# A change to a kernel

A Trainium2 kernel in raw Bass. Each change is traced through the code before it is run; then its result is given, and at the end why.

## The inputs

From the reference program:

~~~python
D_MODEL = 1024
BATCH = 1
SEQ = 512
DEPTH = 2
N_MIXERS = 2
EXPAND = 2
D_INNER = EXPAND * D_MODEL
EPS = 1e-6
GLA_HEADS = 4
GLA_KEY_DIM = D_MODEL // 2
GLA_DK = GLA_KEY_DIM // GLA_HEADS
GLA_DV = D_INNER // GLA_HEADS
GLA_GATE_RANK = 16
GLA_GATE_TAU = 16.0
GLA_CHUNK = 64
GLA_IN = 2 * GLA_KEY_DIM + 2 * D_INNER + GLA_GATE_RANK
S5_GROUP = 16
S5_GROUPS = D_INNER // S5_GROUP
S5_STATE = 64
S5_DT_MIN = 1e-3
S5_DT_MAX = 1e-1
S5_IN = 2 * D_INNER
N_GLA = (DEPTH + 1) // 2
N_S5 = DEPTH // 2
DEPTH_2 = 1
N_META = 16
ROPE_THETA = 10000.0
BLOCK_Q = 128
MLA_HEADS = 8
MLA_Q_RANK = 256
MLA_KV_RANK = 128
MLA_NOPE_DIM = 64
MLA_ROPE_DIM = 32
MLA_QK_DIM = MLA_NOPE_DIM + MLA_ROPE_DIM
MLA_V_DIM = 64
DSA_HEADS = 8
DSA_HEAD_DIM = 64
IDX_HEADS = 8
IDX_DIM = 64
TOPK_MAX = 256
MIX_WIDTH = MLA_HEADS * MLA_V_DIM + DSA_HEADS * DSA_HEAD_DIM
C_IN = sum(IN_SIZES)
D_FF_RAW = -(-8 * D_MODEL // 3)
D_FF = -(-D_FF_RAW // 256) * 256
_drawn_inputs = setup_inputs
def setup_inputs(seed=0):
    out = dict(first_inputs(seed))
    for name, value in second_inputs(seed + 1).items():
        if name != "x":
            out[name + "_2"] = value
    return out
def setup_inputs(seed=0):
    import zlib
    import numpy as np
    out = dict(_drawn_inputs(seed))
    spreads = {}
    factors = {'gla_norm': 3.199,
     'gla_head_gain': 5.782,
     's5_norm': 8.0,
     's5_lam_re': 8.0,
     's5_log_dt': 2.708,
     's5_b_re': 3.427,
     's5_b_im': 3.424,
     's5_c_re': 3.442,
     's5_c_im': 3.415,
     's5_b_glu': 8.0,
     'final_norm': 3.691,
     'attn_norm_g_2': 3.568,
     'mla_q_norm_g_2': 8.0,
     'mla_kv_norm_g_2': 8.0,
     'ffn_norm_g_2': 3.735,
     'final_norm_g_2': 2.783}
    for name, (base, spread) in spreads.items():
        noise = np.random.default_rng([zlib.crc32(name.encode()), seed]).standard_normal(out[name].shape)
        drawn = base * np.exp(spread * noise) if base else spread * noise
        out[name] = __import__('jax').numpy.asarray(drawn.astype(out[name].dtype))
    for name, factor in factors.items():
        out[name] = (out[name] * factor).astype(out[name].dtype)
    return out
~~~

## The kernel

This version passes the check below. Parts that the changes do not touch are left out, as marked.

~~~python
import math
from contextlib import ExitStack
import numpy as np
import concourse.bass as bass
from concourse import mybir
F32 = mybir.dt.float32
I32 = mybir.dt.int32
U32 = mybir.dt.uint32
F32R = mybir.dt.float32r
ALU = mybir.AluOpType
ACT = mybir.ActivationFunctionType
AX_X = mybir.AxisListType.X
P = 128
# ... lines 14 to 21 left out
NPAIR = T // P
# ... lines 23 to 37 left out
NM = 16
T2 = T + NM
HALF = T2 // 2
TPAD = 640
WIDE_UNITS = 5 * 4
ACC_AT = (0, 144, 416, 816, 1344)
MH, MQR, MKR, MNOPE, MROPE, MV = 8, 256, 128, 64, 32, 64
MQK = MNOPE + MROPE
DH, DHD = 8, 64
TOPK = 128
# ... lines 48 to 58 left out
R_C, R_S, R_MC, R_MS, R_P, R_MP, C_CB, R_N = 0, 528, 1056, 1584, 2112, 2240, 2368, 2896
# ... lines 60 to 96 left out
        self.t, self.loads, self.slot = t, loads, t % 2
class Plan:
    def __init__(self):
        self.loads, self.tiles, self.last_use, self.value = [], {}, [], []
# ... lines 101 to 117 left out
def build(nc, a, out):
# ... lines 119 to 180 left out
    plan.tile("kk", ld)
# ... lines 182 to 196 left out
        plan.tile("ukn", ld)
    for _ in range(3):
        plan.tile("ukvv", ld)
# ... lines 200 to 205 left out
    tiles = plan.tiles
# ... lines 207 to 227 left out
    with ExitStack() as ctx:
# ... lines 229 to 342 left out
        PB, o = place("PB", [P, 6, TPAD], lo)
# ... lines 344 to 349 left out
        Km, o = place("Km", [P, MH, T2], u2_lo)
# ... lines 351 to 355 left out
        Vm, o = place("Vm", [P, 5, MH * MV], o)
# ... lines 357 to 363 left out
        mx, o = place("mx", [P, 6, 4], o)
        KR, o = place("KR", [P, T2], o)
# ... lines 366 to 380 left out
        CKh, o = place("CKh", [P, TPAD], o, F32R)
        CKl, o = place("CKl", [P, TPAD], o, F32R)
# ... lines 383 to 385 left out
        PT2 = [place("PT20", [P, 2, TPAD], o)[0], place("PT21", [P, 2, TPAD], pvr_off)[0]]
# ... lines 387 to 396 left out
        PS = ctx.enter_context(nc.psum_tensor("PS", [P, 4, 512], F32))
        PA = ctx.enter_context(nc.psum_tensor("PA", [P, 4, 512], F32))
# ... lines 399 to 401 left out
        tile_done = sem("tile_done")
        slot_free = [sem("slot_free0"), sem("slot_free1")]
# ... lines 404 to 440 left out
        def read_out(eng, tile):
            eng.wait_ge(slot_free[tile.slot], tile.t // 2 + 1)
        mt_in, mt_ps, mt_sb, rt_in, pad_zero = sem("mt_in"), sem("mt_ps"), sem("mt_sb"), sem("rt_in"), sem("pad_zero")
        ro_ps, ro_read, roped, kr_copied, pb_zero = sem("ro_ps"), sem("ro_read"), sem("roped"), sem("kr_copied"), sem("pb_zero")
        wi_ps, wi_ready, idx_ps, relu_ready, acc_used = (
            sem("wi_ps"), sem("wi_ready"), sem("idx_ps"), sem("relu_ready"), sem("acc_used"))
        score_ps, reduced, exp_ready, rsum_ready, p_ready = (
            sem("score_ps"), sem("reduced"), sem("exp_ready"), sem("rsum_ready"), sem("p_ready"))
        pT_ps, pT_sb, pv_out_ps, oa_ready = sem("pT_ps"), sem("pT_sb"), sem("pv_out_ps"), sem("oa_ready")
# ... lines 450 to 455 left out
        def keys(i):
            return NM + (i + 1) * P
        def scores(m, head):
            n = keys(PAIRS[m][1])
            if n <= 512:
                return PA[:, 2 * head + m % 2:2 * head + m % 2 + 1, 0:n]
            return PA[:, 2 * head:2 * head + 2, 0:n // 2]
        def split(ap, i):
            n = keys(i)
            return ap.rearrange("p (h n) -> p h n", h=1 if n <= 512 else 2)
        ROTATIONS = [(QI[:, j, :], 0, P, NM, R_C, tiles["qi"][j]) for j in range(4)]
# ... lines 467 to 474 stand in the diff
                 for c0, w in ([(0, keys(i))] if keys(i) <= 400 else [(0, keys(i) // 2), (keys(i) // 2, keys(i) // 2)])
                 for hp in range(4)]
        assert len(INDEX) == WIDE_UNITS
        PAIRS = []
        for i in range(NPAIR):
# ... lines 480 to 485 stand in the diff
        xt_dram = nc.dram_tensor("xt_rest", (D, T), F32, kind="Internal").ap()
        u_dram = nc.dram_tensor("u_by_block", (DI, T), F32, kind="Internal").ap()
        TWO_PI = 6.283185
        def by_block(ap):
            return ap.rearrange("p (n s) -> p s n", s=TB)
        def sn(ap):
            return ap.rearrange("p (s n) -> p s n", s=TB)
        def slot_view(n, shape, at=0, of=None):
            size = int(np.prod(shape))
            v = (ring if of is None else of)[:, n % NSLOT, at:at + size]
            return v.rearrange("p (k m) -> p k m", k=shape[0]) if len(shape) == 2 else v
        def parts_view(n, shape, at=0):
            return slot_view(n, shape, at, ring_hi), slot_view(n, shape, at, ring_lo)
        def both(pair, *index):
            return tuple(x[index] for x in pair)
# ... lines 501 to 543 left out
        def pe_program(pe):
            def weights_in(n):
                low_parts(pe, n)
            def open_tile(tile):
                weights_in(tile.loads[0])
                if tile.t >= 2:
                    pe.wait_ge(slot_free[tile.slot], tile.t // 2)
            def product(dst, w, x, start, stop):
                pe.matmul(dst, w[0], x[0], start=start, stop=False)
                pe.matmul(dst, w[0], x[1], start=False, stop=False)
                return pe.matmul(dst, w[1], x[0], start=False, stop=stop)
            def feature_tile(tile, weights, rhs, nk, width=T, rows=P, split=None, beside=None):
                open_tile(tile)
                for k in range(nk):
                    if split:
                        pe.wait_ge(xlo_ready, SPLITS[split][0] + k + 1)
                    w, x = weights(k), rhs(k)
                    if width == T:
                        m = product(PS[0:rows, 2 * tile.slot, 0:T], w, x, k == 0, k == nk - 1)
                    else:
                        for h in range(2):
                            m = product(PS[0:rows, 2 * tile.slot + h, 0:HALF], w, tuple(y[:, h * HALF:(h + 1) * HALF] for y in x),
                                        k == 0, k == nk - 1)
                    if k == nk - 1:
                        m.then_inc(tile_done, 1)
                    if beside:
                        beside(k)
            def pair_stage(stage, rhs, width=T, split=None, then=None, beside=None, between=None):
                first = tiles[stage][:2] if split else []
                for tile in first:
                    open_tile(tile)
                for k in range(KD if split else 0):
                    pe.wait_ge(xlo_ready, SPLITS[split][0] + k + 1)
                    for i, tile in enumerate(first):
                        w = parts_view(tile.loads[0], (KD, 2 * P))
                        m = product(PS[:, 2 * tile.slot, 0:T], both(w, slice(None), k, slice(i * P, (i + 1) * P)), rhs(k),
                                    k == 0, k == KD - 1)
                        if k == KD - 1:
                            m.then_inc(tile_done, 1)
                    if between:
                        between(k)
                for i, tile in enumerate(tiles[stage]):
                    if i >= len(first):
                        w = parts_view(tile.loads[0], (KD, 2 * P))
                        feature_tile(tile, lambda k: both(w, slice(None), k, slice((i % 2) * P, (i % 2 + 1) * P)), rhs, KD, width,
# ... lines 589 to 592 left out
            def single_stage(stage, rhs, split=None):
                for i, tile in enumerate(tiles[stage]):
                    w = parts_view(tile.loads[0], (KI, P))
                    feature_tile(tile, lambda k: both(w, slice(None), k), rhs, KI, split=split if i == 0 else None)
# ... lines 597 to 599 left out
            def token_stage(stage, x, ntiles, then=None):
                for i, tile in enumerate(tiles[stage]):
                    first = 2 * (i % ((ntiles + 1) // 2))
                    count = min(2, ntiles - first)
                    for j in range(2):
# ... lines 605 to 612 left out
                        else:
                            m.then_inc(tile_done, 1)
# ... lines 615 to 656 left out
            for i, tile in enumerate(first):
                for k in range(KD):
                    m = pe.matmul(PS[:, 2 * tile.slot, 0:T], wl[:, k, i * P:(i + 1) * P], HTh[:, k, :], start=False, stop=k == KD - 1)
                m.then_inc(tile_done, 1)
# ... lines 661 to 703 left out
            for tt in range(NPAIR):
                for h in range(GH):
# ... lines 706 to 712 left out
                    for e in range(4):
                        dst = PA[:, 2 + no % 2, e * P:(e + 1) * P]
# ... lines 715 to 740 left out
            def dense(stage, m, k0, k1):
# ... lines 742 to 755 left out
                if k1 == KD:
                    ins.then_inc(tile_done, 1)
# ... lines 758 to 873 left out
            def fin_rows():
                pe.wait_ge(rstd_ready, NORMS["attn"][1] + 1)
                for of, to in ((2, PA[:, 0:2, :]), (0, PA[:, 2:4, :])):
                    to = to.rearrange("p a b -> p (a b)")
                    for j, w in token_tiles(T2):
                        m = pe.matmul(to[:, j * P:j * P + w], st[0:w, of, j:j + 1].broadcast_to([w, P]),
# ... lines 880 to 882 left out
            def queries(k):
                return both(U2, slice(None), k, slice(NM, T2))
            def keyed(k):
                return both(U2, slice(None), k, slice(0, T2))
            def rotate(n):
                x, lo_row, hi_row, t0, c, tile = ROTATIONS[n]
                read_out(pe, tile)
# ... lines 890 to 893 left out
                width = T2 - t0
                rows = MQK if hi_row == MQK else P
# ... lines 896 to 901 left out
            def index_scores(n):
                i, hp, c0, w = INDEX[n]
                if n == 0:
                    pe.wait_ge(roped, FIRST_QS)
# ... lines 906 to 922 left out
            def ck_rows():
                pe.wait_ge(rstd_ready, NORMS["ck"][1] + 1)
                pe.wait_ge(ro_read, FIRST_QS)
                for name in ("cq", "ckv"):
                    at, width, place_ = CK_PARTS[name]
                    for j, w in token_tiles(width):
                        m = pe.matmul(place_()[:, j * P:j * P + w], rsc[0:w, at + j:at + j + 1].broadcast_to([w, P]),
# ... lines 930 to 938 left out
            w = parts_view(tiles["kk"][0].loads[0], (KD, KRW))
            feature_tile(tiles["kk"][0], lambda k: both(w, slice(None), k, slice(0, KKW)), keyed, KD, T2, KKW)
            rotate(2)
            feature_tile(tiles["ckv"][0], lambda k: both(w, slice(None), k, slice(KKW, KRW)), keyed, KD, T2)
            rotate(3)
            def head_weights(i):
                if i == 0:
                    rotate(4)
                    read_out(pe, tiles["ckv"][0])
                    read_out(pe, tiles["kk"][0])
                    for t in range(NPAIR):
                        m = pe.matmul(PS[:, 3, 384 + 8 * t:384 + 8 * t + 8], KR[MQK:MQK + 8, NM + t * P:NM + (t + 1) * P],
                                      con[MQK:MQK + 8, C_ID + MQK:C_ID + MQK + 8], start=True, stop=True)
# ... lines 952 to 971 left out
            pe.wait_ge(pad_zero, 2)
            def tokens(k, b):
                return U2hf[:, k * T2 + b * P:k * T2 + (b + 1) * P], U2lf[:, k * T2 + b * P:k * T2 + (b + 1) * P]
            token_stage("vs", tokens, 5, then=lambda i, j: rotate(FIRST_QS + 4 + 2 * i + j) if 2 * i + j < 5 else None)
            norm_applied(pe, "ck")
            w = parts_view(tiles["uqr"][0].loads[0], (2, MH * MQK))
            for i, tile in enumerate(tiles["uqr"]):
                feature_tile(tile, lambda k: both(w, slice(None), k, slice(MH * MNOPE + i * P, MH * MNOPE + (i + 1) * P)),
                             lambda k: both((CQh, CQl), slice(None), k), 2)
            for i, tile in enumerate(tiles["uqn"]):
                feature_tile(tile, lambda k: both(w, slice(None), k, slice(i * P, (i + 1) * P)),
# ... lines 983 to 1007 stand in the diff
                    before = p - 1 if keys(i) <= 512 else p
                    if before > 0:
                        pe.wait_ge(reduced, 2 * before)
                n = keys(i)
                for b in range(scores(p, 0).shape[1]):
                    w = n // scores(p, 0).shape[1]
                    ks = slice(b * w, (b + 1) * w)
                    qs = slice(i * P, (i + 1) * P)
                    for h in range(2):
                        r = slice(h * 64, h * 64 + 64)
                        dst = scores(p, h)[:, b, :]
                        if kind == "mla":
                            m = pe.matmul(dst, Qm[0:MQK, 2 * hp + h, qs], Km[0:MQK, 2 * hp + h, ks], start=True, stop=True)
# ... lines 1021 to 1036 stand in the diff
                kind, i, hp = PAIRS[p]
                pe.wait_ge(pT_sb, p + 1)
                if p >= 2:
                    pe.wait_ge(oa_ready, p - 1)
                vals = Vm if kind == "mla" else VS
                for j in range(i + 2):
                    for h in range(2):
# ... lines 1044 to 1050 stand in the diff
                    transposed(p - 2)
                if p >= 3:
                    with_values(p - 3)
            pair_stage("attn_out", lambda k: both((OAh, OAl), slice(None), k), split="oa")
            for i, tile in enumerate(tiles["ffn_up"]):
                open_tile(tile)
                w = parts_view(tile.loads[0], (2 * KD, P))
                for k, b in [(k, b) for k in range(KD) for b in range(2)] if i == 0 else [(k, b) for b in range(2) for k in range(KD)]:
                    if i == b == 0:
                        pe.wait_ge(xlo_ready, SPLITS["ffn"][0] + k + 1)
                    m = product(PS[:, 2 * tile.slot + b, :], both(w, slice(None), b * KD + k), both((U3h, U3l), slice(None), k),
# ... lines 1062 to 1064 left out
                m.then_inc(tile_done, 1)
# ... lines 1066 to 1074 left out
            for i, tile in enumerate(tiles["ffn_down"]):
                for j in range(2):
                    open_tile(tile) if j == 0 else weights_in(tile.loads[1])
                    w = parts_view(tile.loads[j], (11, P))
                    for k in range(11 * j, 11 * j + 11):
                        if i == 0:
                            pe.wait_ge(xlo_ready, SPLITS["h"][0] + k + 1)
                        m = product(PS[:, 2 * tile.slot, :], both(w, slice(None), k - 11 * j), (hfh(k), HFl[:, k, :]),
# ... lines 1083 to 1087 left out
                m.then_inc(tile_done, 1)
# ... lines 1089 to 1093 left out
        def act_program(act):
# ... lines 1095 to 1119 left out
            def output_squares(stage, name, src):
                for i, tile in enumerate(tiles[stage]):
                    split_weights(tile.loads[-1] + 1)
                    if i > 0:
                        read_out(act, tiles[stage][i - 1])
                        square(name, i - 1, src(i - 1), T)
                    act.wait_ge(tile_done, tile.t + 1)
                read_out(act, tiles[stage][-1])
# ... lines 1128 to 1130 left out
            def split_weights(upto):
                while done[0] <= min(upto, len(plan.loads) - 1):
                    n = done[0]
                    done[0] += 1
                    act.wait_ge(landed[n % NSLOT], plan.value[n])
                    act.activation(ring_hi[:, n % NSLOT, 0:plan.size[n]], ring[:, n % NSLOT, 0:plan.size[n]], ACT.Copy)\
                        .then_inc(whi_ready, 1)
            def high(name, i, src, dst):
                if name in VALS:
                    act.wait_ge(val_ready, VALS[name] + i + 1)
                act.activation(dst, src, ACT.Copy).then_inc(xhi_ready, 1)
            def high_normed(name, dst, width=T):
                for i in range(SPLITS[name][1]):
                    high(name, i, sq[:, i % 2, 0:width], dst(i))
            def evac(tile, dst, func=ACT.Copy, rows=P, **kw):
                split_weights(tile.loads[-1] + 1)
                act.wait_ge(tile_done, tile.t + 1)
                return act.activation(dst, PS[0:rows, 2 * tile.slot, 0:T], func, **kw).then_inc(slot_free[tile.slot], 1)
# ... lines 1149 to 1166 left out
            act.activation(pv[:], PA[:, 3, 3 * P:3 * P + PV_N], ACT.Copy).then_inc(pv_sb, 1)
            act.wait_ge(pv_sb, 1)
            def input_tile(k):
                act.wait_ge(xT_ps, k + 1)
                act.activation(XT[:, k, :], x_bank(k), ACT.Copy).then_inc(xT_odd, 1)
            def input_high(k):
                act.wait_ge(*((xT_odd, (k + 1) // 2) if k % 2 else (xT_even, k // 2 + 1)))
                act.activation(HTh[:, k, :], XT[:, k, :], ACT.Copy, scale=pv[:, PV_GLA + k:PV_GLA + k + 1]).then_inc(xhi_ready, 1)
# ... lines 1175 to 1204 left out
            def value(i):
                tile = tiles["gla_v"][i]
                split_weights(tile.loads[-1] + 1)
                act.wait_ge(tile_done, tile.t + 1)
# ... lines 1209 to 1211 left out
                m.then_inc(slot_free[tile.slot], 1)
# ... lines 1213 to 1256 left out
            def output_high(i):
                act.wait_ge(val_ready, VALS["o"] + i + 1)
                act.activation(by_pair(Oh[:, i, :]), O[:, :, i, :], ACT.Copy).then_inc(xhi_ready, 1)
# ... lines 1260 to 1267 left out
            for i in range(2):
                act.activation(PT[:, 4 * i:4 * i + 4, :].rearrange("p a b -> p (a b)"), PS[:, 1 + 2 * i, :], ACT.Copy).then_inc(pt_sb, 1)
# ... lines 1270 to 1273 left out
            for i, tile in enumerate(tiles["gla_out"]):
# ... lines 1275 to 1278 left out
                act.wait_ge(tile_done, tile.t + 1)
# ... lines 1280 to 1293 left out
            def part_tile(m):
                tile = tiles["glu_a"][m]
                n = KI + m
                act.wait_ge(tile_done, tile.t + 1)
                act.wait_ge(z_out[n % 2], 16 * (n // 2))
                act.activation(SZ5[n % 2], PS[:, 2 * tile.slot, :], ACT.Copy).then_inc(slot_free[tile.slot], 1)
# ... lines 1300 to 1305 left out
            def columns(b):
# ... lines 1307 to 1309 left out
                act.activation(CZ[:, b % 2, :], PS[:, 3, 0:2 * P], ACT.Copy).then_inc(cz_sb, 1)
# ... lines 1311 to 1320 left out
            def b_rows(b, h):
# ... lines 1322 to 1324 left out
                act.activation(WB[:, 4 * h:4 * h + 4, :], PS[:, 1, :].rearrange("p (g m) -> p g m", g=4), ACT.Copy).then_inc(wb_sb, 1)
# ... lines 1326 to 1340 left out
            def outputs_of(b):
# ... lines 1342 to 1344 left out
                act.activation(YB.rearrange("p (s g i) -> p s g i", s=TB, g=4), PA[:, 0, :].rearrange("p (g s i) -> p s g i", g=4, s=TB),
                               ACT.Copy).then_inc(y_sb, 1)
# ... lines 1347 to 1361 left out
            for b in range(NBATCH):
# ... lines 1363 to 1376 left out
                if b == GA + 1:
                    act.wait_ge(gelu_done, GA)
                    act.wait_ge(tile_done, tiles["s5_z"][-1].t + 1)
# ... lines 1380 to 1393 left out
            def last_out(m):
                split_weights(tiles["glu_a"][m].loads[0] + 1)
# ... lines 1396 to 1407 left out
            for i, tile in enumerate(tiles["s5_glu"]):
                split_weights(tile.loads[-1] + 1)
                read_out(act, tile)
# ... lines 1411 to 1417 left out
            def fin_parts(i):
                read_out(act, tiles["s5_out"][i])
                act.activation(U2h[:, i, NM:T2], XT[:, i, :], ACT.Copy, scale=g12[:, i:i + 1]).then_inc(xhi_ready, 1)
# ... lines 1421 to 1429 left out
            for i, tile in enumerate(tiles["s5_out"]):
                split_weights(tile.loads[-1] + 1)
                if i > 0:
                    fin_parts(i - 1)
                if i == 4:
                    act.wait_ge(mt_ps, 1)
                    act.activation(Mm[:], PA[:, 2, 0:KD * NM].rearrange("p (k m) -> p k m", k=KD), ACT.Copy).then_inc(mt_sb, 1)
                if i == 6:
                    act.wait_ge(mg_ready, 1)
                    act.activation(U2h[:, :, 0:NM], Mg[:], ACT.Copy).then_inc(mh_ready, 1)
                act.wait_ge(tile_done, tile.t + 1)
# ... lines 1441 to 1450 left out
            def wide(tile, dst, rows=slice(0, P)):
                split_weights(tile.loads[-1] + 1)
                act.wait_ge(tile_done, tile.t + 1)
                act.activation(dst.rearrange("p (h n) -> p h n", h=2), PS[rows, 2 * tile.slot:2 * tile.slot + 2, 0:HALF], ACT.Copy)\
                    .then_inc(slot_free[tile.slot], 1)
            for i, tile in enumerate(tiles["qi"]):
                evac(tile, QI[:, i, :])
            tile = tiles["kk"][0]
            split_weights(tile.loads[-1] + 1)
            act.wait_ge(tile_done, tile.t + 1)
            for h in range(2):
                m = act.activation(KI_[h * 64:h * 64 + 64, :].rearrange("p (h n) -> p h n", h=2),
                                   PS[0:64, 2 * tile.slot:2 * tile.slot + 2, 0:HALF], ACT.Copy)
            m.then_inc(ki_copied, 1)
            split_weights(tiles["cq"][0].loads[-1] + 1)
# ... lines 1466 to 1476 left out
            act.activation(WI[:], PS[:, 3, 384:384 + 8 * NPAIR].rearrange("p (i h) -> p i h", i=NPAIR), ACT.Copy, scale=8 ** -0.5)\
# ... lines 1478 to 1480 left out
            for tile in (*tiles["ckv"], *tiles["cq"]):
                read_out(act, tile)
# ... lines 1483 to 1495 left out
            for i, tile in enumerate(tiles["qs"]):
# ... lines 1497 to 1499 left out
                if i == 1:
                    high_normed("cq", lambda i: CQh[:, i, :])
                    high("ckv", 0, ssq[:, 0:T2], CKh[:, 0:T2])
            for i, tile in enumerate(tiles["ks"]):
                wide(tile, KS[:, i, :])
            for i, tile in enumerate(tiles["vs"]):
                split_weights(tile.loads[-1] + 1)
                act.wait_ge(tile_done, tile.t + 1)
# ... lines 1508 to 1552 stand in the diff
            split_weights(tiles["attn_out"][0].loads[0] + NSLOT - 1)
            def ffn_parts(i):
                read_out(act, tiles["attn_out"][i])
                act.activation(U3h[:, i, :], XT[:, i, :], ACT.Copy, scale=pv[:, PV_FFN + i:PV_FFN + i + 1]).then_inc(xhi_ready, 1)
                square("ffn", i, XT[:, i, :], T)
            for i, tile in enumerate(tiles["attn_out"]):
                split_weights(tile.loads[-1] + 1)
                if i > 0:
                    ffn_parts(i - 1)
                act.wait_ge(tile_done, tile.t + 1)
            ffn_parts(KD - 1)
            split_weights(tiles["ffn_up"][0].loads[-1] + 1)
            std("ffn", T, D)
            for i, tile in enumerate(tiles["ffn_up"]):
                split_weights(tile.loads[-1] + 1)
# ... lines 1568 to 1574 left out
            for i, tile in enumerate(tiles["ffn_down"]):
                split_weights(tile.loads[-1] + 1)
                if i > 0:
                    read_out(act, tiles["ffn_down"][i - 1])
                    square("fin2", i - 1, XT[:, i - 1, :], T)
                if i == 5:
                    act.wait_ge(ot_ps, 4)
                    for tt in range(NPAIR):
                        act.activation(OT[:, tt, 0:T], PA[:, tt, :], ACT.Copy).then_inc(ot_copied, 1)
                act.wait_ge(tile_done, tile.t + 1)
            link(act.activation(warm[:], con[:, C_EPS:C_EPS + 1], ACT.Sqrt))
            read_out(act, tiles["ffn_down"][-1])
# ... lines 1587 to 1591 left out
            for tt in range(NPAIR):
                act.activation(OT[:, tt, 0:T], OT[:, tt, 0:T], ACT.Copy, scale=rsc[:, tt:tt + 1]).then_inc(ot_first, 1)
        def dve_program(dve):
# ... lines 1595 to 1618 left out
            def norm(name, src, dst, gain, width, then=None):
                scales(name, width)
                for i in range(NORMS[name][2]):
                    dve.scalar_tensor_tensor(out=dst(i), in0=src(i), scalar=pv[:, gain + i:gain + i + 1], in1=scale_rows(width),
# ... lines 1623 to 1625 left out
            def norm_split(name, src, hi, lo_, gain, width, r=None):
                r = scale_rows(width) if r is None else r
# ... lines 1628 to 1636 left out
            tt, ts, stt = dve.tensor_tensor, dve.tensor_scalar, dve.scalar_tensor_tensor
# ... lines 1638 to 1671 left out
            dve.wait_ge(tile_done, tile.t + 1)
            tt(R16[:], PS[:, 2 * tile.slot, 0:T], rs1[:], ALU.mult).then_inc(slot_free[tile.slot], 1)
# ... lines 1674 to 1799 left out
            def gate(i):
                tile = tiles["gla_z"][i]
                dve.wait_ge(tile_done, tile.t + 1)
                tt(SZ[:, i % 2, :], PS[:, 2 * tile.slot, :], rs1[:], ALU.mult).then_inc(slot_free[tile.slot], 1)
# ... lines 1804 to 1845 left out
            for i, tile in enumerate(tiles["gla_out"]):
# ... lines 1847 to 1855 left out
                dve.wait_ge(tile_done, tile.t + 1)
                dve.tensor_tensor(XT[:, i, :], XT[:, i, :], PS[:, 2 * tile.slot, :], ALU.add).then_inc(slot_free[tile.slot], 1)
# ... lines 1858 to 1920 left out
            def scaled(stage, m):
                tile = tiles[stage][m]
                dve.wait_ge(tile_done, tile.t + 1)
                if stage == "s5_z" and m >= 2:
                    dve.wait_ge(z_out[m % 2], 16 * (m // 2))
                tt(U[:, m, :] if stage == "s5_u" else SZ5[m % 2], PS[:, 2 * tile.slot, :], rs5[:], ALU.mult)\
                    .then_inc(slot_free[tile.slot], 1)
# ... lines 1928 to 1970 left out
            for i, tile in enumerate(tiles["s5_glu"]):
# ... lines 1972 to 1982 left out
                dve.wait_ge(tile_done, tile.t + 1)
# ... lines 1984 to 1986 left out
                tt(sq[:, i % 2, 0:T], PS[:, 2 * tile.slot, :], SZ5[i % 2], ALU.add).then_inc(slot_free[tile.slot], 1)
# ... lines 1988 to 1995 left out
            dve.memset(U2hf[:, KD * T2:U2W].bitcast(F32), 0.0).then_inc(pad_zero, 1)
            dve.memset(U2lf[:, KD * T2:U2W].bitcast(F32), 0.0).then_inc(pad_zero, 1)
# ... lines 1998 to 2015 left out
            for i, tile in enumerate(tiles["s5_out"]):
                dve.wait_ge(tile_done, tile.t + 1)
                tt(by_block(XT[:, i, :]), by_block(XT[:, i, :]), sn(PS[:, 2 * tile.slot, :]), ALU.add).then_inc(slot_free[tile.slot], 1)
# ... lines 2019 to 2021 left out
                if i == 5:
                    dve.wait_ge(mt_sb, 1)
                    tt(Mg[:], Mm[:], pv[:, PV_ATT:PV_ATT + KD].unsqueeze(2).broadcast_to([P, KD, NM]), ALU.mult).then_inc(mg_ready, 1)
# ... lines 2025 to 2034 left out
            dve.memset(CKh[:, T2:TPAD].bitcast(F32), 0.0).then_inc(pad_zero, 1)
            dve.memset(CKl[:, T2:TPAD].bitcast(F32), 0.0).then_inc(pad_zero, 1)
# ... lines 2037 to 2056 left out
            def scaled_out(tile, dst, rows=slice(0, P)):
                dve.wait_ge(tile_done, tile.t + 1)
                tt(halves(dst, 2), PS[rows, 2 * tile.slot:2 * tile.slot + 2, 0:HALF], halves(cs[rows, :], 2), ALU.mult)\
                    .then_inc(slot_free[tile.slot], 1)
            def latent_queries(i):
                tile = tiles["cq"][i]
                dve.wait_ge(tile_done, tile.t + 1)
                tt(CQ[:, i, :], PS[:, 2 * tile.slot, 0:T], cs[:, NM:T2], ALU.mult).then_inc(slot_free[tile.slot], 1)
            def rotate(n):
                x, lo_row, hi_row, t0, c, tile = ROTATIONS[n]
                width = T2 - t0
# ... lines 2068 to 2070 left out
                tt(halves(ro[r, n % 2, 0:width], 2), PA[r, 2 * (n % 2):2 * (n % 2) + 2, 0:width // 2],
                   halves(rt[r, sin + t0:sin + T2], 2), ALU.mult).then_inc(ro_read, 1)
                link(tt(x[r, :], x[r, :], rt[r, c + t0:c + T2], ALU.mult))
                dve.wait_ge(ro_read, n + 1)
                if n < FIRST_QR:
                    tt(x[r, :], x[r, :], ro[r, n % 2, 0:width], ALU.add).then_inc(roped, 1)
                else:
                    for j in range(4):
                        q = slice(j * MROPE, (j + 1) * MROPE)
                        ins = tt(Qm[MNOPE:MQK, 4 * (n - FIRST_QR) + j, :], x[q, :], ro[q, n % 2, 0:width], ALU.add)
                    ins.then_inc(roped, 1)
# ... lines 2082 to 2084 left out
            link(dve.memset(KR[0:64, :], 0.0))
            scaled_out(tiles["kk"][0], KR[64:KKW, :], slice(64, KKW))
# ... lines 2087 to 2093 left out
            def causal(i):
                return rt[:, C_CB + T2 - keys(i):C_CB + T2]
            def summed_up(n):
# ... lines 2097 to 2099 left out
                for h in range(2):
                    of, weight = RL[:, n % 2, h, 0:w], WI[:, i, 2 * hp + h:2 * hp + h + 1]
                    if hp == h == 0:
                        link(ts(here, of, weight, None, ALU.mult))
                    else:
                        ins = stt(out=here, in0=of, scalar=weight, in1=here, op0=ALU.mult, op1=ALU.add)
# ... lines 2106 to 2109 left out
                if hp == 3 and c0 + w == keys(i):
                    link(tt(acc_of(i), acc_of(i), causal(i), ALU.subtract))
            chosen = [0]
            def select(rounds):
                for _ in range(rounds):
                    i, last = chosen[0] // (TOPK // 8), chosen[0] % (TOPK // 8) == TOPK // 8 - 1
# ... lines 2116 to 2118 left out
                    if last:
                        link(ts(acc_of(i), acc_of(i), TAKEN, 1.0, ALU.is_equal, ALU.subtract))
# ... lines 2121 to 2138 left out
            stt(out=ssq[:, 0:T2], in0=CK[:], scalar=pv[:, PV_GKV:PV_GKV + 1], in1=CK_PARTS["ckv"][2](),
                op0=ALU.mult, op1=ALU.mult).then_inc(val_ready, 1)
            for k in range(2):
                low("cq", k, sq[:, k, 0:T], CQh[:, k, :], CQl[:, k, :])
            low("ckv", 0, ssq[:, 0:T2], CKh[:, 0:T2], CKl[:, 0:T2])
            for n in range(12, len(INDEX)):
                summed_up(n)
                select(1)
# ... lines 2147 to 2156 stand in the diff
                dve.tensor_copy(OA[:, (0 if kind == "mla" else 4) + hp, i * P:(i + 1) * P], PS[:, 2 + p % 2, 2 * P:3 * P])\
                    .then_inc(oa_ready, 1)
            def inverse_sums(p):
                for n in (2 * p, 2 * p + 1):
                    dve.wait_ge(exp_ready, n + 1)
                    dve.reciprocal(mx[:, n % 6, 2:3], mx[:, n % 6, 1:2]).then_inc(rsum_ready, 1)
            dve.wait_ge(pb_zero, 1)
            for p, (kind, i, hp) in enumerate(PAIRS):
                if p >= 4:
                    output(p - 4)
                nk = keys(i)
                bias = causal(i) if kind == "mla" else acc_of(i)
                dve.wait_ge(score_ps, p + 1)
                if p >= 3:
                    dve.wait_ge(pT_ps, p - 2)
                for h in range(2):
# ... lines 2173 to 2179 stand in the diff
                    k = p - XT_PAIR
# ... lines 2181 to 2187 stand in the diff
                dve.wait_ge(xhi_ready, SPLITS["ffn"][0] + i + 1)
                stt(out=U3l[:, i, :], in0=XT[:, i, :], scalar=pv[:, PV_FFN + i:PV_FFN + i + 1], in1=U3h[:, i, :].bitcast(F32),
                    op0=ALU.mult, op1=ALU.subtract).then_inc(xlo_ready, 1)
            for i in range(KD):
                low("oa", i, OA[:, i, :], OAh[:, i, :], OAl[:, i, :])
            norm_applied(dve, "fin")
            for i, tile in enumerate(tiles["attn_out"]):
                dve.wait_ge(tile_done, tile.t + 1)
                tt(XT[:, i, :], XT[:, i, :], PS[:, 2 * tile.slot, :], ALU.add).then_inc(slot_free[tile.slot], 1)
# ... lines 2197 to 2204 left out
            for i, tile in enumerate(tiles["ffn_up"]):
                dve.wait_ge(tile_done, tile.t + 1)
                tt(SF[:, i % 2, :], PS[:, 2 * tile.slot, :], rs1[:], ALU.mult).then_inc(gate_ready, 1)
                tt(HF[:, i, :], PS[:, 2 * tile.slot + 1, :], rs1[:], ALU.mult).then_inc(slot_free[tile.slot], 1)
# ... lines 2209 to 2211 left out
                read_out(dve, tile)
                tt(HF[:, i, :], HF[:, i, :], SF[:, i % 2, :], ALU.mult).then_inc(h_ready, 1)
            low("h", KF - 1, HF[:, KF - 1, :], hfh(KF - 1), HFl[:, KF - 1, :])
            for i, tile in enumerate(tiles["ffn_down"]):
                sum_squares("fin2", i - 1)
                dve.wait_ge(tile_done, tile.t + 1)
                tt(XT[:, i, :], XT[:, i, :], PS[:, 2 * tile.slot, :], ALU.add).then_inc(slot_free[tile.slot], 1)
                read_out(dve, tile)
                ts(FO[:, i, :], XT[:, i, :], pv[:, PV_FIN2 + i:PV_FIN2 + i + 1], None, ALU.mult).then_inc(fo_ready, 1)
# ... lines 2221 to 2224 left out
            for j in range(NPAIR):
                ts(OT[:, j, T:D], PA[:, j, :], rsc[:, j:j + 1], None, ALU.mult).then_inc(ot_second, 1)
        def pool_program(pool):
# ... lines 2228 to 2233 left out
            def split_weights(upto):
                while done[0] <= min(upto, len(plan.loads) - 1):
                    n = done[0]
                    done[0] += 1
                    if n in DVE_LOADS:
                        continue
                    at = slice(0, plan.size[n])
                    pool.wait_ge(whi_ready, n + 1)
                    pool.tensor_tensor(ring_lo[:, n % NSLOT, at], ring[:, n % NSLOT, at], ring_hi[:, n % NSLOT, at].bitcast(F32),
                                       ALU.subtract).then_inc(wlo_ready, 1)
                    low_parts(pool, n)
            split_weights(S5_LOAD)
            pool.wait_ge(pw_ready, 1)
            pool.wait_ge(tile_done, tiles["gla_out"][-1].t + 1)
            def factor(i, b):
                return PW[:, i, :, b * BG:(b + 1) * BG].rearrange("p k g -> p g k").unsqueeze(3).broadcast_to([P, BG, TB, SGRP])
            def rows(ap):
                return ap.rearrange("p (g j) -> p g j", g=BG).unsqueeze(2).broadcast_to([P, BG, TB, SGRP])
# ... lines 2252 to 2271 left out
                link(pool.tensor_tensor(four(W1[b % 3][:]), factor(0, b), rows(CZ[:, p, 0:P]), ALU.mult))
                link(pool.tensor_tensor(four(w_tmp[:]), factor(1, b), rows(CZ[:, p, P:2 * P]), ALU.mult))
                pool.tensor_tensor(W1[b % 3][:], W1[b % 3][:], w_tmp[:], ALU.add).then_inc(w_ready, 1)
                pool.wait_ge(w_ready, b + 1)
            split_weights(tiles["s5_out"][0].loads[0])
            pool.wait_ge(xlo_ready, sum(SPLITS["z"]))
            pool.dma_start(MT[0:NM, :], a["meta_tokens_2"]).then_inc(mt_in, 16)
            pool.dma_start(rt[:], a["rotary_constants"]).then_inc(rt_in, 16)
# ... lines 2280 to 2287 stand in the diff
            pool.wait_ge(p_ready, 2 * MH * NPAIR)
            split_weights(len(plan.loads) - 1)
        def sp_program(sp):
            def factor_loads(b):
                gs = slice(b * BG, (b + 1) * BG)
                if b == 0:
                    sp.wait_ge(tile_done, tiles["gla_z"][-1].t + 1)
                if b >= 2:
# ... lines 2296 to 2319 left out
            for n, parts in enumerate(plan.loads):
                if n >= NSLOT:
                    if n - NSLOT in HALVES:
                        sp.wait_ge(half_used, HALVES.index(n - NSLOT) + 1)
                    else:
                        sp.wait_ge(tile_done, plan.last_use[n - NSLOT] + 1)
                for src, at, shape, *cols in parts:
                    dst = slot_view(n, shape, at)
                    sp.dma_start(dst[:, :, cols[0]] if cols else dst, src).then_inc(landed[n % NSLOT], 16)
# ... lines 2329 to 2331 left out
                if n == S5_LOAD + 2:
                    for tile in tiles["gla_out"][-2:]:
                        read_out(sp, tile)
# ... lines 2335 to 2391 left out
~~~

## The check

Each version is built for the chip and then run in the instruction-level simulator with its race detector on. The run must end, and the outputs must be finite and agree with the reference within bounds. A version can fail by a data race, a semaphore race, a deadlock, NaN or inf, wrong values, a read of memory that it has not written, or a refusal by the build. The simulator fills memory that was never written with NaN and refuses most reads of bytes that still belong to an earlier tile. The race detector takes semaphore waits and drains, with what follows from them, as order. Queue order serves between TensorE's matmuls and transposes, except in the row-tile case below; on another engine it does not order a compute instruction's write after an earlier compute instruction's read, whatever the distance. It also counts as data races, when nothing orders them, two engines on one PSUM bank and 32-partition quadrant, reads included; two matmuls from different row tiles of one tiling mode into one bank and quadrant; and two Pool instructions in which different Q7 cores both read or both write the same 16 partitions, the cores being counted from each operand's start partition. A wait on an engine's compute instruction covers its earlier compute instructions. Most reads of SBUF or PSUM bytes last written under another tensor's name are refused, padding included.

## Change 1, to the kernel above

~~~diff
--- before.py
+++ after.py
@@ -467,8 +467,9 @@
         ROTATIONS += [(KI_[:], 0, P, 0, R_C, tiles["kk"][0])]
         FIRST_QS = len(ROTATIONS)
         ROTATIONS += [(QS[:, j, :], 0, P, NM, R_C, tiles["qs"][j]) for j in range(4)]
+        ROTATIONS += [(KR[:], MNOPE, MQK, 0, R_MC, tiles["kk"][0])]
+        KEYS_TURNED = len(ROTATIONS)
         ROTATIONS += [(KS[:, j, :], 0, P, 0, R_C, tiles["ks"][j]) for j in range(4)]
-        ROTATIONS += [(KR[:], MNOPE, MQK, 0, R_MC, tiles["kk"][0])]
         FIRST_QR = len(ROTATIONS)
         ROTATIONS += [(QR[:, j, :], 0, P, NM, R_MC, tiles["uqr"][j]) for j in range(2)]
         INDEX = [(i, hp, c0, w) for i in range(NPAIR)
@@ -480,6 +481,9 @@
             for kind in ("dsa", "mla") if i == 0 else ("mla", "dsa"):
                 PAIRS += [(kind, i, hp) for hp in range(4)]
         FIRST_MLA = PAIRS.index(("mla", 0, 0))
+        def turned_banks(p):
+            return PA if p == len(PAIRS) - 1 else PS
+        OUT_SPLIT, FIRST_CHOICE = len(PAIRS) - 8, 3
         XT_PAIR = len(PAIRS) - KD - 1
         z_dram = nc.dram_tensor("z_gates", (DI, T), F32, kind="Internal").ap()
         g_dram = nc.dram_tensor("glu_parts", (DI, T), F32, kind="Internal").ap()
@@ -983,25 +987,11 @@
                              lambda k: both((CQh, CQl), slice(None), k), 2)
                 if i < 2:
                     rotate(FIRST_QR + i)
-            w = parts_view(tiles["ukn"][0].loads[0], (MH * P,))
-            pe.wait_ge(pad_zero, 4)
-            for i, tile in enumerate(tiles["ukn"]):
-                feature_tile(tile, lambda k: both(w, slice(None), slice(i * P, (i + 1) * P)),
-                             lambda k: (CKh[:, 0:T2], CKl[:, 0:T2]), 1, T2)
-            for i, tile in enumerate(tiles["ukvv"]):
-                open_tile(tile)
-                for b in range(2 if i < 2 else 1):
-                    t0 = (2 * i + b) * P
-                    m = product(PS[:, 2 * tile.slot + b, :], (CKh[:, t0:t0 + P], CKl[:, t0:t0 + P]),
-                                both(w, slice(None), slice(MH * MNOPE, MH * P)), True, True)
-                m.then_inc(tile_done, 1)
             def scored(p):
                 kind, i, hp = PAIRS[p]
                 if p == 0:
                     pe.wait_ge(ro_read, len(ROTATIONS))
                     pe.wait_ge(roped, len(ROTATIONS))
-                    for tile in tiles["ukvv"][-2:]:
-                        read_out(pe, tile)
                 if p == FIRST_MLA:
                     pe.wait_ge(kr_copied, 1)
                 if p > 0:
@@ -1021,16 +1011,36 @@
                         else:
                             m = pe.matmul(dst, QS[r, hp, qs], KS[r, hp, ks], start=True, stop=True)
                 m.then_inc(score_ps, 1)
+            EARLY = 2
+            w = parts_view(tiles["ukn"][0].loads[0], (MH * P,))
+            pe.wait_ge(pad_zero, 4)
+            for i, tile in enumerate(tiles["ukn"]):
+                feature_tile(tile, lambda k: both(w, slice(None), slice(i * P, (i + 1) * P)),
+                             lambda k: (CKh[:, 0:T2], CKl[:, 0:T2]), 1, T2)
+            for i, tile in enumerate(tiles["ukvv"]):
+                open_tile(tile)
+                for b in range(2 if i < 2 else 1):
+                    t0 = (2 * i + b) * P
+                    m = product(PS[:, 2 * tile.slot + b, :], (CKh[:, t0:t0 + P], CKl[:, t0:t0 + P]),
+                                both(w, slice(None), slice(MH * MNOPE, MH * P)), True, True)
+                m.then_inc(tile_done, 1)
+                if i < EARLY:
+                    scored(i)
             def transposed(p):
                 i = PAIRS[p][1]
-                if p > 0:
-                    pe.wait_ge(pT_sb, p)
-                if i + 2 > 4 and p >= 2:
-                    pe.wait_ge(oa_ready, p - 1)
+                if p == 0:
+                    for tile in tiles["ukvv"][-2:]:
+                        read_out(pe, tile)
+                to = turned_banks(p)
+                if to is PS:
+                    if p > 0:
+                        pe.wait_ge(pT_sb, p)
+                    if i + 2 > 4 and p >= 2:
+                        pe.wait_ge(oa_ready, p - 1)
                 for h in range(2):
                     pe.wait_ge(p_ready, 2 * p + h + 1)
                     for j in range(i + 2):
-                        dst = PS[:, h, j * P:(j + 1) * P] if j < 4 else PS[:, 2 + p % 2, h * P:(h + 1) * P]
+                        dst = to[:, h, j * P:(j + 1) * P] if j < 4 else to[:, 2 + p % 2, h * P:(h + 1) * P]
                         ins = pe.transpose(dst, PB[:, (2 * p + h) % 6, j * P:(j + 1) * P], ident)
                 ins.then_inc(pT_ps, 1)
             def with_values(p):
@@ -1044,7 +1054,7 @@
                         ins = pe.matmul(PS[h * 64:h * 64 + 64, 2 + p % 2, 2 * P:3 * P], vals[:, j, (2 * hp + h) * 64:(2 * hp + h + 1) * 64],
                                         PT2[p % 2][:, h, j * P:(j + 1) * P], start=j == 0, stop=j == i + 1)
                 ins.then_inc(pv_out_ps, 1)
-            for p in range(len(PAIRS) + 3):
+            for p in range(EARLY, len(PAIRS) + 3):
                 if p < len(PAIRS):
                     scored(p)
                 if 2 <= p < len(PAIRS) + 2:
@@ -1508,45 +1518,58 @@
                 for b in range(2 if i < 2 else 1):
                     m = act.activation(VS[:, 2 * i + b, :], PS[:, 2 * tile.slot + b, :], ACT.Copy, scale=st[:, 2, 2 * i + b:2 * i + b + 1])
                 m.then_inc(slot_free[tile.slot], 1)
+            def rotary_keys(j):
+                ins = act.activation(Km[MNOPE:MQK, 2 * j:2 * j + 2, :],
+                                     KR[MNOPE:MQK, :].unsqueeze(1).broadcast_to([MROPE, 2, T2]), ACT.Copy)
+                if j == 3:
+                    ins.then_inc(kr_copied, 1)
             for i, tile in enumerate(tiles["uqr"]):
                 evac(tile, QR[:, i, :], scale=-MQK ** -0.5)
+            act.wait_ge(roped, KEYS_TURNED)
+            rotary_keys(0)
             for i, tile in enumerate(tiles["uqn"]):
                 act.wait_ge(tile_done, tile.t + 1)
                 act.activation(Qm[0:MNOPE, 2 * i, :], PS[0:64, 2 * tile.slot, 0:T], ACT.Copy, scale=-MQK ** -0.5)
                 act.activation(Qm[0:MNOPE, 2 * i + 1, :], PS[64:P, 2 * tile.slot, 0:T], ACT.Copy, scale=-MQK ** -0.5)\
                     .then_inc(slot_free[tile.slot], 1)
+                if i < 3:
+                    rotary_keys(i + 1)
             for i, tile in enumerate(tiles["ukn"]):
                 act.wait_ge(tile_done, tile.t + 1)
                 for h in range(2):
                     ins = act.activation(Km[0:MNOPE, 2 * i + h, :].rearrange("p (h n) -> p h n", h=2),
                                          PS[h * 64:h * 64 + 64, 2 * tile.slot:2 * tile.slot + 2, 0:HALF], ACT.Copy)
                 ins.then_inc(slot_free[tile.slot], 1)
-            for i, tile in enumerate(tiles["ukvv"]):
-                act.wait_ge(tile_done, tile.t + 1)
-                nb = 2 if i < 2 else 1
-                act.activation(Vm[:, 2 * i:2 * i + nb, :], PS[:, 2 * tile.slot:2 * tile.slot + nb, :], ACT.Copy).then_inc(slot_free[tile.slot], 1)
-            split_weights(tiles["attn_out"][0].loads[0])
             def exponentials(p):
                 nk = keys(PAIRS[p][1])
                 for n in (2 * p, 2 * p + 1):
                     act.wait_ge(reduced, n + 1)
                     act.activation(PB[:, n % 6, 0:nk], PB[:, n % 6, 0:nk], ACT.Exp, scale=-1.0, bias=mx[:, n % 6, 0:1],
                                    accum_out=mx[:, n % 6, 1:2]).then_inc(exp_ready, 1)
+            for i, tile in enumerate(tiles["ukvv"]):
+                if i == 1:
+                    exponentials(0)
+                act.wait_ge(tile_done, tile.t + 1)
+                nb = 2 if i < 2 else 1
+                act.activation(Vm[:, 2 * i:2 * i + nb, :], PS[:, 2 * tile.slot:2 * tile.slot + nb, :], ACT.Copy).then_inc(slot_free[tile.slot], 1)
             def copy_transposed(p):
                 i = PAIRS[p][1]
+                of = turned_banks(p)
                 act.wait_ge(pT_ps, p + 1)
                 if p >= 2:
                     act.wait_ge(pv_out_ps, p - 1)
                 n = min(i + 2, 4) * P
-                ins = act.activation(PT2[p % 2][:, :, 0:n], PS[:, 0:2, 0:n], ACT.Copy)
+                ins = act.activation(PT2[p % 2][:, :, 0:n], of[:, 0:2, 0:n], ACT.Copy)
                 if i + 2 > 4:
-                    ins = act.activation(PT2[p % 2][:, :, n:n + P], PS[:, 2 + p % 2, 0:2 * P].rearrange("p (h n) -> p h n", h=2), ACT.Copy)
+                    ins = act.activation(PT2[p % 2][:, :, n:n + P], of[:, 2 + p % 2, 0:2 * P].rearrange("p (h n) -> p h n", h=2), ACT.Copy)
                 ins.then_inc(pT_sb, 1)
             for p in range(len(PAIRS) + 2):
-                if p < len(PAIRS):
+                if 0 < p < len(PAIRS):
                     exponentials(p)
                 if p >= 2:
                     copy_transposed(p - 2)
+                if p == OUT_SPLIT:
+                    split_weights(tiles["attn_out"][0].loads[0])
             for i in range(KD):
                 act.wait_ge(oa_ready, len(PAIRS) - (KD - 1 - i) if i >= 4 else PAIRS.index(("mla", NPAIR - 1, i)) + 1)
                 high("oa", i, OA[:, i, :], OAh[:, i, :])
@@ -2147,10 +2170,6 @@
             for n, rounds in zip(range(FIRST_QS, len(ROTATIONS)), (5, 5, 4, 4, 4, 4, 3, 2, 1, 0, 0)):
                 rotate(n)
                 select(rounds)
-                if n == FIRST_QR - 1:
-                    dve.wait_ge(roped, FIRST_QR)
-                    dve.wait_ge(tile_done, tiles["vs"][-1].t + 1)
-                    dve.tensor_copy(Km[MNOPE:MQK, :, :], KR[MNOPE:MQK, :].unsqueeze(1).broadcast_to([MROPE, MH, T2])).then_inc(kr_copied, 1)
             def output(p):
                 kind, i, hp = PAIRS[p]
                 dve.wait_ge(pv_out_ps, p + 1)
@@ -2173,7 +2192,7 @@
                     n = 2 * p + h
                     dve.tensor_tensor_reduce(split(PB[:, n % 6, 0:nk], i), scores(p, h), split(bias, i), 1.0, -TAKEN, ALU.add, ALU.min,
                                              mx[:, n % 6, 0:1]).then_inc(reduced, 1)
-                if 0 < p <= 3 * TOPK // 16:
+                if 0 <= p - FIRST_CHOICE < 3 * TOPK // 16:
                     select(1)
                 inverse_sums(p)
                 if 0 <= p - XT_PAIR < KD:
@@ -2181,7 +2200,13 @@
                     stt(out=XT[:, k, :], in0=XT[:, k, :], scalar=pv[:, PV_FIN + k:PV_FIN + k + 1], in1=rs1[:], op0=ALU.mult, op1=ALU.mult)\
                         .then_inc(normed, 1)
             assert chosen[0] == NPAIR * (TOPK // 8)
-            for p in range(len(PAIRS) - 4, len(PAIRS)):
+            output(len(PAIRS) - 4)
+            for n in (2 * len(PAIRS) - 2, 2 * len(PAIRS) - 1):
+                dve.wait_ge(p_ready, n)
+                dve.wait_ge(rsum_ready, n + 1)
+                nk = keys(PAIRS[n // 2][1])
+                ts(PB[:, n % 6, 0:nk], PB[:, n % 6, 0:nk], mx[:, n % 6, 2:3], None, ALU.mult).then_inc(p_ready, 1)
+            for p in range(len(PAIRS) - 3, len(PAIRS)):
                 output(p)
             def ffn_low(i):
                 read_out(dve, tiles["attn_out"][i])
@@ -2280,8 +2305,7 @@
             split_weights(tiles["vs"][0].loads[-1])
             pool.wait_ge(acc_used, len(INDEX))
             pool.memset(PB[:], 0.0).then_inc(pb_zero, 1)
-            split_weights(tiles["attn_out"][0].loads[0])
-            for n in range(2 * MH * NPAIR):
+            for n in range(2 * MH * NPAIR - 2):
                 nk = keys(PAIRS[n // 2][1])
                 pool.wait_ge(rsum_ready, n + 1)
                 pool.tensor_scalar(PB[:, n % 6, 0:nk], PB[:, n % 6, 0:nk], mx[:, n % 6, 2:3], None, ALU.mult).then_inc(p_ready, 1)
~~~

### Trace

1. Hunks in order.
- ROTATIONS: the KR entry moves from index FIRST_QR-1 to just after the four QS entries; KEYS_TURNED is new.
- turned_banks(p): PA for the last pair, else PS. OUT_SPLIT = len(PAIRS)-8, FIRST_CHOICE = 3.
- PE: `scored` is defined before ukn/ukvv; scored(0) and scored(1) are issued after ukvv tiles 0 and 1; the read_out of the last ukvv tiles moves to transposed(0).
- PE: transposed uses `to`, and skips the pT_sb and oa_ready waits on PA. The main loop starts at EARLY.
- ACT: rotary_keys writes Km[64:96] in four pieces. exponentials(0) is placed before ukvv tile 1. split_weights moves to OUT_SPLIT.
- DVE: the Km copy is removed; selects shift to p=3..26; the last two scalings of PB move from Pool to DVE.
- Pool: one split_weights is removed and the loop is shorter by 2.

2. Constants. T=512 (NPAIR=4), T2=528. PAIRS holds 4·2·4=32 entries. keys(i)=144, 272, 400, 528. ROTATIONS: qi 4, KI_ 1 (FIRST_QS=5), QS 5..8, KR 9, KEYS_TURNED=10, KS 10..13, FIRST_QR=14, QR 14,15; the total of 16 is unchanged. DVE's zip has 11 rounds for n=5..15, which matches.

3. Does the PE rotation order still suit the new index? `rotate(FIRST_QS + 4 + 2*i + j) if 2*i+j<5` issues 9..13 during vs. QS rotations come earlier in left-out lines. Rotation 9 waits `read_out(pe, kk tile)`, long satisfied. Earlier KS 0..3 rotated at 9..12 and KR at 13; now KS 0..3 are 10..13, each later than before, and ks tiles precede vs. `rows = MQK if hi_row == MQK else P` follows the tuple. PA slots alternate by n%2 on both engines through the same n. KR's sum is written into KR[64:96], and roped counts n+1 in order. Nothing stale follows.

4. Is Km written before its reads? The ACT copy waits `roped, KEYS_TURNED`=10, so KR[64:96] is final. KR's rows 96..103 (head weights) are not touched. Does Km alias something live? Km is placed at u2_lo. The old DVE copy waited `tile_done, tiles["vs"][-1].t + 1`, meaning the PE reads of U2 were finished. ACT's first rotary_keys(0) follows evac of uqr tiles, each waiting `tile_done, tile.t+1` with uqr after vs, so PE's vs matmuls are covered. It also waited roped FIRST_QR, that is, rotations of KS and KR. Other readers of U2 space: DVE low parts wrote U2l (PE already consumed them). Memset pad writes were waited by PE. The Km rows 0:64 writes by ACT at ukn previously sat on that same region behind waits of the same kind, so the region is free of earlier ACT uses as well; ACT's own earlier writes to the overlay are ordered through PE reads of them.

5. Operand legality: Km partitions 64..95 out and KR[64:96] in, unsqueezed and broadcast to [32,2,528]; ACT Copy with a step-0 input dim. A 32-partition access starts at 64, in both cases. The old copy had the same form of broadcast, to [MROPE, MH, T2]. kr_copied is incremented by the j=3 piece. i<3 gives pieces 1,2,3 after uqn tiles 0..2, so all four are issued. A wait on the fourth covers the earlier ones. PE waits kr_copied 1 at FIRST_MLA.

6. FIRST_MLA: i==0 gives ("dsa","mla"), so PAIRS 0..3 are dsa and 4..7 mla; FIRST_MLA=4. Scored(0) and (1) are dsa, reading QS and KS; these need roped=16 and ro_read=16. Rotations 14,15 come from PE before ukn, and DVE performs them. roped for QR needs `Qm[MNOPE:MQK]` only. No wait cycle: DVE's rotations need uqr evac by ACT, which precedes uqn. PE sits at scored(0) after ukvv tile 0 with roped 16; DVE reaches 16 without any later PE work.

7. PSUM for scored(0): `PA[:, 2*head + m%2]`, m=PAIRS[p][1]... scores(m) uses n=144, so banks 0,2 for p=0 and 1,3 for p=1. Rotation readers of PA are covered by ro_read 16. Other PA readers before include those of the ck_rows (PA place_) rows, read by DVE; these precede by program order the DVE rotations 9+ or val_ready chain consumed by uqr matmuls. That was so before, with ro_read 16 being the guard. p=1 with `p > 0`: n=144≤512, before = 0, so no wait; banks differ from p=0.

8. PS occupancy between ukvv tiles: ukvv tiles use slots; scores write only PA. ukvv tile 2 has open_tile waiting slot_free[slot] at t//2, which is ACT's read of ukvv tile 0. ACT: i=0 evac, then exponentials(0) waits reduced 1,2, which needs DVE at p=0: `pb_zero` 1, score_ps 1. Pool's pb_zero waits acc_used 20 and the split_weights up to vs; all early. score_ps(0) comes after ukvv tile 0's matmuls. DVE p=0 then proceeds. Tile 1 (t+1) then evac by ACT. PE: tile 1 matmul waits slot_free from ukn's last tile, done before. No cycle.
DVE then inverse_sums(0) waits exp_ready 2: satisfied by ACT. DVE p=1 waits score_ps 2, from scored(1) after tile 1. ACT exponentials(1) comes after ukvv evac of tile 2, whose open waits on tile 0's release. Good.

9. Does PB or PT2 overlay Vm, CKh or ring areas still in use? PB was zeroed by Pool after acc_used and DVE's writes to PB previously waited for scored(0), which came after all ukvv tiles' matmuls and read_out of the last two ukvv tiles. Now DVE's PB writes occur while ukvv tile 2 still reads CKh/CKl. But Pool memsets PB at pb_zero, independent of ukvv, so PB cannot overlap CK under the passing code. `mx` is placed after Vm, before KR. First DVE write to mx follows score_ps 1, fine. PT20 is written in copy_transposed(0), after ACT evac of ukvv and transposed(0), which follows the whole ukvv loop. PT21 likewise. Good.

10. transposed(0) writes PS banks 0,1; read_out for ukvv's last two tiles covers both slots. For p=1, scored needs nothing of it. Loop range(2,35): p=2 does scored(2), transposed(0); p=3 transposed(1), with_values(0). Same as before. scored(2) waits `reduced, 2*before`, before=1: requires reduced 2. ok.

11. transposed(31) to PA. i=3, so dst for j<4: PA[:,h,0:512] banks 0 and 1, and j=4: PA[:, 2+31%2=3, h*128]. When? At loop p=33. Who last used PA? scores(31): n=528 → both heads, banks 0..3, read by DVE's reduce of p=31, and the transposes need p_ready 63 and 64, which follow exponentials(31), which follow reduced 64. So p_ready 64 implies DVE reads of PA done. But p_ready 63 (h=0) gates the first writes: PA[:,0,..], plus PA bank 3 for j=4. Bank 3 is head 1's scores. Is n=63's reduce finished when p_ready reaches 63? p_ready 63 is now incremented by DVE's `ts` for n=62, after both reduces in DVE order and after inverse_sums(31), which waits exp_ready 64. So reduced 64 is complete.

12. p_ready counting: DVE waits `p_ready, n` for n=62: value 62, all from Pool. Then increments to 63; n=63: wait 63, inc to 64. Pool's last is n=61. The Pool increments up to 62 are completed before DVE's wait of 62, so increments are ordered. Pool final wait `p_ready, 2*MH*NPAIR`=64 ok.

13. Race on PB: DVE `ts` on PB slot n%6 after exp (rsum waits imply exp_ready). rsum_ready n+1 waits own reciprocal. Other DVE output(28) placed before: waits pv_out_ps 29, with PE's with_values(28) at loop p=31. No dependence on p_ready 63. Outputs 29..31 follow, fine: with_values(29) at p=32 issued after transposed(30), needing p_ready 62 from Pool. PB reuse: p≥3 waits pT_ps p-2, unchanged.

14. ACT copy_transposed(31) reads PA banks 0,1,3. Any concurrent user of PA? The skipped pT_sb wait: transposed(31) may run while ACT reads PS for 30: other banks. But ordering with later with_values(31): waits pT_sb 32. with_values(30) at loop p=33 writes PS[:,2,256:384], after transposed(31); waits pT_sb 31 and oa_ready 29. The j=4 transposes of 30 are in PS bank 2, read by ACT before pT_sb 31. with_values(29) writes bank 3, output(29) reads bank 3 — no conflict with PA. with_values(31) writes PS bank 3, `oa_ready, p-1`=30, so output(29) done. with_values(31) previously relied on the same. Is "fin" handling using PA? fin_rows wrote PA long before. ffn rows later use PA perhaps; left out, but they need attn_out results, after with_values(31), after pT_sb 32.

15. Collision of PE writing PS bank 2 (with_values(30)) with DVE output(28) reading it: oa_ready 29 covers. attn_out's open_tile writes PS slot banks: previously the last transposes preceded. It waits slot_free counters from ukvv, and also PS bank 0/2 readers: OA parts xlo_ready for k, `oa` splits. The first two tiles write banks 2 and 0 at k=0. Readers: ACT copy of pair 30 from PS 0,1,2, ordered by pT_sb 31 waited in with_values(30). DVE output(30) reads bank 2: oa_ready 31. The open waits xlo_ready for k=0 = low("oa",0), issued by DVE after output(31) in queue; wait on it covers earlier ones. Good.

16. Selects: condition 0≤p-3<24 gives p=3..26. Chosen total before the loop: 64 minus 24=40. acc_of(i) completes when chosen hits 16(i+1). Before-loop: rounds finish acc 0,1 (32) and 8 of acc 2. acc 2 needs 8 more: p=3..10 done. acc 3 needs 16 more: p=11..26. When are DSA pairs used? dsa i=0: p 0..3; i≥1: mla then dsa: i=1 mla 8..11, dsa 12..15; i=2 mla 16..19, dsa 20..23; i=3 mla 24..27, dsa 28..31. acc 2 ready by 10 <20; acc 3 by 26 <28. Good.

17. Weight splitting: moving ACT split_weights(attn_out load 0) to p=24. Pool's removed split now occurs at the end with split_weights(len-1), after p_ready 64. Does something need the low part earlier? low_parts waits for attn_out only. Pool waits whi_ready; ACT splits attn_out loads up to +NSLOT-1 after its loop. Pool's final waits p_ready 64, independent of attn_out. Does DVE_LOADS include some? Left out; DVE's handling is unchanged. Hidden lines cannot be resolved. The ACT split at p=24 writes ring_hi; the ring slot's previous readers are earlier PE loads, long finished, ordered through landed. ring_lo by Pool later: fine.

18. The DVE `ts` on PB follows pad zeros in PB for columns ≥nk; nk=528 while transposes read 640: pads from the Pool memset, untouched. rotary_keys with CK pads: pad_zero 4 wait kept. Moved ACT copies ahead of Km[0:64] writes target different partitions.

19. Removed waits: DVE's wait on roped FIRST_QR and vs tile_done. Did the latter order DVE's later Qm writes by rotations 14,15, over U2 space? Rotations 14,15 wait for uqr's rotate matmuls on PE, issued after vs. Ordered. Vm writes by ACT follow uqn onward. Closed.

20. Weighing: the riskiest new access is transposed(31) into PA bank 3 while head 1's scores were there; DVE's own order with `dve.wait_ge(rsum_ready, n + 1)` and p_ready 63 closes it. The early scores into PA are closed by ro_read 16. Left-out lines leave some risk in placement and weight splits. The forecast is a pass.

Verdict before the run: it passes the check (chance of passing: 80 in 100).

### Result

The version deadlocked.

~~~text
DeadlockException: Deadlock detected!
simulate(): machine quiescent with 31 timeline(s) still parked — deadlock:
  core 0 I-10608: parked on SemWait { wait: SyncWait { sync_type: semaphore, id: 103, ant_name: Some("tile_done"), wait_mode: sem_ge_imm, wait_value: Some(133), wait_reg: None }, receive_overhead_ns: 8 }
  core 0 I-13467: parked on SemWait { wait: SyncWait { sync_type: semaphore, id: 220, ant_name: Some("ro_ps"), wait_mode: sem_ge_imm, wait_value: Some(15), wait_reg: None }, receive_overhead_ns: 7 }
[cut]
~~~

## Trying a fix

The cut message shows waits for `tile_done` 133 and `ro_ps` 15. The latter is `rotate(14)` on DVE, whose partner `rotate(FIRST_QR)` on PE follows the "uqr" products. The former is likely ACT waiting in `evac` for the first "uqr" tile. Before its scaling loop, Pool now splits only up to `tiles["vs"][0].loads[-1]`. The deleted `split_weights(tiles["attn_out"][0].loads[0])` also made the low parts of the "uqr" and "ukn" loads. Pool instead waits for `rsum_ready` 1, which needs scores that PE issues after those products: a cycle. The repair must split through "ukn" before the loop. Restoring the "attn_out" bound would make another cycle, since ACT makes that high part at `OUT_SPLIT`, after copies that need `p_ready`.

~~~diff
--- before.py
+++ after.py
@@ -2306,4 +2306,5 @@
             pool.wait_ge(acc_used, len(INDEX))
             pool.memset(PB[:], 0.0).then_inc(pb_zero, 1)
+            split_weights(tiles["ukn"][0].loads[-1])
             for n in range(2 * MH * NPAIR - 2):
                 nk = keys(PAIRS[n // 2][1])
~~~

Pool now makes the "uqr" and "ukn" low parts before it waits for a reciprocal. ACT makes their high parts no later than the "uqr" evacuations, through `split_weights(tile.loads[-1] + 1)`, if the two loads are adjacent as is likely. The "attn_out" load stays late on both engines. The hidden load order and faults masked by the deadlock, such as the early scores, the overlay under `Km` or the last transposes in `PA`, remain the risk; a pass is favoured. Chance of passing: 83 in 100.

The patched version passed the check.

The pass bears out the cause and cures the fault, though the patched version was not run on a chip. Pool makes the low parts that the products need before it waits for a reciprocal, and the "attn_out" split stays late, so of the removed early split only the part that the products before the scores need comes back. That two loads are adjacent and which engine waits for `tile_done` were guesses at left-out lines. The early scores and `PA` transposes were not tested alone.

## Why change 1 failed

The rule is that a wait must not stand ahead of work, in its engine's program order, on which its own increment depends. It comes from the code's waits and the message. Before the change, the early Pool split kept this order. A chip would hang as well: the Trainium skill, on debugging hangs, lists unsatisfiable semaphore waits as a cause.

The trace in hindsight. Step 17 went wrong. It asked about the removed Pool call, then answered "low_parts waits for attn_out only". The argument of `split_weights` is an upper bound: the body runs `while done[0] <= min(upto, len(plan.loads) - 1)`. Listing the stages opened on PE between `token_stage("vs", ...)` and `scored(0)` would have shown which loads the removed call covered besides the first of attn_out.

Step 6, "No wait cycle", followed PE, ACT and DVE and left Pool's weight splitting out. Step 8 has the same gap: it checked slot_free and `pb_zero` but not `weights_in`, and so declared "No cycle" for code that is not reached. Step 20 named weight splits as a residual risk without testing them. Step 7 has a slip that does not bear on the result: in `scores(m, head)`, `m` is the pair's index and not `PAIRS[p][1]`, and the banks that the step names are those of the pair's index.

The `p_ready` count in step 12 and the select count in step 16 hold, and the patched version leaves both as they are.

To carry over. When a call that works up to a bound is removed or moved behind a waiting loop, list every item between the previous bound and the removed one, and check whether the loop's own waits depend on a consumer of any of them.
